# A change to a kernel

A Trainium2 kernel in raw Bass. Each change is traced through the code before it is run; then its result is given, and at the end why.

## The inputs

From the reference program:

~~~python
D_MODEL = 1024
BATCH = 1
SEQ = 512
DEPTH = 1
HEAD_DIM = 64
D_MIX = D_MODEL
A_HEADS = D_MIX // 2 // HEAD_DIM
A_KV = A_HEADS // 4
B_HEADS = D_MIX // 2 // HEAD_DIM
B_KV = B_HEADS // 4
D_A = A_HEADS * HEAD_DIM
D_B = B_HEADS * HEAD_DIM
KV_A = A_KV * HEAD_DIM
KV_B = B_KV * HEAD_DIM
N_HEADS_TOTAL = A_HEADS + B_HEADS
SWA_WINDOW = 128
ATTN_BLOCK = 128
CMP_LEN = 32
CMP_STRIDE = 16
CMP_HIDDEN = 256
SEL_LEN = 64
SEL_TOPK = 16
NSA_WINDOW = 512
NSA_Q_CHUNK = 32
N_NSA_BRANCHES = 3
N_BUCKETS = 32
MAX_DISTANCE = 128
FORCE_BONUS = 1e4
EPS = 1e-6
PROJ_SIZES = (D_A, KV_A, KV_A, D_A,
              D_B, KV_B, KV_B, KV_B, KV_B, KV_B, KV_B, D_B, B_HEADS * N_NSA_BRANCHES)
D_PROJ = sum(PROJ_SIZES)
CONV_WIDTH = D_MODEL
CONV_K = 3
RET_HEADS = 4
RET_QK_DIM = D_MODEL // RET_HEADS
RET_V_DIM = 2 * RET_QK_DIM
RET_QK = RET_HEADS * RET_QK_DIM
RET_V = RET_HEADS * RET_V_DIM
CHUNK = 128
ROPE_BASE = 10000.0
D_FF = -(-8 * D_MODEL // (3 * 256)) * 256
def setup_inputs(seed=0):
    out = dict(first_inputs(seed))
    for name, value in second_inputs(seed + 1).items():
        if name != "x":
            out[name + "_2"] = value
    return out
def setup_inputs(seed=0):
    import zlib
    import numpy as np
    out = dict(_drawn_inputs(seed))
    spreads = {}
    factors = {'b_ada': 8.0,
     'norm_gain': 3.95,
     'b_nsa_gate': 8.0,
     'q_gain_a': 8.0,
     'k_gain_a': 8.0,
     'sinks': 32.564,
     'q_gain_b': 8.0,
     'k_gain_cmp': 8.0,
     'k_gain_sel': 8.0,
     'k_gain_win': 8.0,
     'cmp_pos_k': 8.0,
     'w_cmp_k1': 3.727,
     'w_cmp_k2': 3.877,
     'rel_bias': 2.795,
     'g_ret_2': 14.527,
     'g_ffn_2': 5.334}
    for name, (base, spread) in spreads.items():
        noise = np.random.default_rng([zlib.crc32(name.encode()), seed]).standard_normal(out[name].shape)
        drawn = base * np.exp(spread * noise) if base else spread * noise
        out[name] = __import__('jax').numpy.asarray(drawn.astype(out[name].dtype))
    for name, factor in factors.items():
        out[name] = (out[name] * factor).astype(out[name].dtype)
    return out
~~~

## The kernel

This version passes the check below. Parts that the changes do not touch are left out, as marked.

~~~python
from contextlib import ExitStack
import numpy as np
import concourse.bass as bass
from concourse import mybir
F32 = mybir.dt.float32
F32R = mybir.dt.float32r
ACT = mybir.ActivationFunctionType
ALU = mybir.AluOpType
AX = mybir.AxisListType.X
P = 128
S = 512
NI = S // P
D = 1024
KT = D // P
SLOTS = 4
AHEAD = 2
HD = 64
EPS = 1e-6
BIG = 1e30
LINE = 384
NC_PAD = 32
# ... lines 22 to 24 left out
D_FF = 2816
FT = D_FF // P
KC, VC, KA, VA, KS, VS, KW, VW, QA, QB, ZA, ZB = 0, 1, 2, 3, 4, 5, 6, 7, 8, 12, 16, 20
IN_COLS = [1792, 1920, 512, 640, 2048, 2176, 2304, 2432]
Q_COLS = [0, 1280]
Z_COLS = [768, 2560]
GB_COL = 3072
GA_COL, GR_COL = 9216, 10240
# ... lines 33 to 42 stand in the diff
NORM_GROUPS = [(0, 4), (4, 8), (8, 11)]
BCAST_AT = {19: (0, 1, 2), 20: (3, 4, 5), 21: (6, 7, 8), 22: (9, 10)}
NORM_O = [O_WO, O_O, O_DOWN]
RS_BANK = [4, 5, 6, 4]
# ... lines 47 to 53 left out
        self.i, self.branch = divmod(self.group, 3)
# ... lines 55 to 57 left out
        self.width = P * blocks
        self.first_block = self.i + 1 - blocks
# ... lines 60 to 64 left out
class Own:
    def __init__(self, eng, sem):
        self.eng, self.sem, self.base, self.n, self.it, self.per = eng, sem, 0, 0, None, 0
# ... lines 68 to 71 left out
    def wait(self):
        v = self.base + self.n
        self.eng.wait_ge(self.sem, v if self.it is None else self.it * self.per + v)
    def begin(self, it, per, first=0):
        self.base += self.n
        self.n, self.it, self.per = 0, it, per
# ... lines 78 to 82 left out
        self.n, self.it = 0, None
def at(it, per, base):
    return base if it is None else it * per + base
def hybrid_block(nc, x, c, w_ada, b_ada, norm_gain, w_in, b_nsa_gate, q_gain_a, k_gain_a, sinks,
# ... lines 87 to 92 left out
    with ExitStack() as stack:
        KB = 1024
        BASE = 16512
        def sb(name, shape, kb, dt=F32):
            return nc.alloc_sbuf_tensor_at(name, shape, dt, offset=BASE + int(kb * KB))
# ... lines 98 to 103 left out
        def const(name, shape, dt=F32):
            t = sb(name, shape, c_at[0] / KB, dt)
            c_at[0] += (int(np.prod(shape[1:])) * 4 + 31) // 32 * 32
            return t
# ... lines 108 to 117 left out
        gains = const("gains", [P, 6])
        line_far = const("bias_far", [P, 8])
        nsink = const("sinks_negated", [P, 8])
        gate_bias = const("gate_bias", [P, 24])
        gates = const("branch_gates", [P, NI, 24])
        sumsq = const("sum_squares", [P, NI])
        msq = const("mean_squares", [P, NI])
        rstd = const("rstd", [P, NI])
# ... lines 126 to 131 stand in the diff
        cmask = const("compressed_mask", [P, NI, NC_PAD])
        cmin = const("compressed_min", [P, 2, 16])
        cden = const("compressed_sum", [P, 2, 16])
        ccoef = const("compressed_coefficient", [P, NI, 8])
        w2k = sb("w_cmp_k2_twice", [P, 2, 2, HD], 56)
        w2v = sb("w_cmp_v2", [P, 2, HD], 57)
        vbd = const("v_compressed_diagonal", [P, 2, 4 * HD])
# ... lines 139 to 149 left out
        R = 60
        x_t = sb("x_t", [P, KT, S], R + 131)
        x_tok = sb("x_tok", [P, NI, D], R)
        t_h = sb("t_h", [P, KT, S], R)
        ada = sb("w_ada_shift_scale", [P, KT, 2048], R + 16)
# ... lines 155 to 161 stand in the diff
        sqx = sb("sqx", [P, D], R + 83)
        onehot = sb("onehot", [33, 2, LINE], R + 87)
        band_a = sb("band_a", [P, 8, 256], R)
        band_b = sb("band_b", [P, 8, S], R + 8)
        w1 = sb("w_cmp1", [P, CMP_T, 256], R + 24)
        shifted = sb("shifted", [P, 2, S], R + 40)
        xp = sb("cmp_in", [P, CMP_T, 2, NC_PAD], R + 44)
# ... lines 169 to 177 stand in the diff
        pt = sb("probs_t", [P, 2, S], R + 28)
        ob = sb("out_b", [P, NI, S], R + 32)
        oa = sb("out_a", [P, S], R + 40)
        o_tmp = sb("out_tmp", [P, S], R + 42)
        y_f = sb("y_f", [P, 2, NI, P], R + 44)
        y_hi = sb("y_hi", [P, KT, S], R + 48, F32R)
        y_lo = sb("y_lo", [P, KT, S], R + 64, F32R)
# ... lines 185 to 231 left out
        act_lo = sb("act_lo", [P, FT, S], R + 44, F32R)
        y_out = sb("y_out", [P, KT, S], R + 99)
        out_tok = sb("out_tok", [P, NI, D], R)
        ps = nc.alloc_psum_tensor("ps", [P, 8, S], F32)
        raw_in = [sem(f"raw_in{s}") for s in range(SLOTS)]
        raw_in2 = [sem(f"raw_in2_{s}") for s in range(SLOTS)]
        hi_done, lo_done = sem("hi_done"), sem("lo_done")
# ... lines 239 to 247 stand in the diff
                 "spill_done lgexp_done delta_done af_done ah_done al_done "
                 "lgt_done strip_done rot_done qkh_done qkl_done vtr_mm vh_done vl_done rs_mm pm_done ph_done pl_done rpv_mm "
                 "hsum_done mu_mm sub_done hsq_done hssq_done rst_mm rms2_done rrs_done rbc_mm val_done rh_done rl_done "
                 "back_in pool_own2 ob_done decay_done hpair_done ret_ev far_done mg_done mh_done ml_done prod_done fh_done fl_done fin_mm fin_a fin_d out_done").split()
# ... lines 252 to 261 stand in the diff
            if first and o >= 4:
# ... lines 263 to 273 stand in the diff
            mm.then_inc(unit_done, 1)
        def act_convert(act, it, per, u, kts=KT):
            slot = u % SLOTS
            act.wait_ge(raw_in[slot], at(it, 4 * per, 16 * (u // SLOTS + 1)))
            if u < U_PAIRED:
                act.wait_ge(raw_in2[slot], at(it, 4 * per, 16 * (u // SLOTS + 1)))
            if u >= SLOTS:
                act.wait_ge(unit_done, at(it, per, u - 3))
            act.activation(whi[:, slot, 0:kts], raw[:, slot, 0:kts], ACT.Copy).then_inc(hi_done, 1)
        def dve_convert(dve, it, per, u, kts=KT):
            slot = u % SLOTS
            dve.wait_ge(hi_done, at(it, per, u + 1))
            nc.vector.tensor_tensor(wlo[:, slot, 0:kts], raw[:, slot, 0:kts], whi[:, slot, 0:kts].bitcast(F32),
                                    ALU.subtract).then_inc(lo_done, 1)
        def act_out(act, it, per, u, dst, o, func, scale=1.0):
            count = at(it, per, u + 1)
            apart(act, it)
            act.wait_ge(unit_done, count)
            act.activation(dst, ps[:, o % 4], func, scale=scale).then_inc(evac, 1)
# ... lines 293 to 301 left out
        w_in_v = w_in[0].rearrange("(k p) n -> p k n", p=P)
# ... lines 303 to 313 left out
        def _(sp):
            def rows(dst, first, src):
                sp.dma_start(dst[first:first + src.shape[0], :], src).then_inc(m["vec_in"], 16)
# ... lines 317 to 330 left out
            sp.dma_start(x_tok[:], x[0].rearrange("(i p) d -> p i d", p=P)).then_inc(m["x_in"], 16)
            for k in range(KT):
                sp.dma_start(ada[:, k], w_ada_v[:, k, 0:2048]).then_inc(ada_in[k // 2], 16)
            def load(it, per, u, src, kts=KT):
                slot = u % SLOTS
                if u >= SLOTS:
                    converted = at(it, per, u - 3)
                    apart(sp, it)
                    sp.wait_ge(hi_done, converted)
                    sp.wait_ge(lo_done, converted)
                sp.dma_start(raw[:, slot, 0:kts], src).then_inc(raw_in[slot], 16)
            def load_pair(u, dst, dst2, src, src2):
                if u >= SLOTS:
                    sp.wait_ge(hi_done, u - 3)
                    sp.wait_ge(lo_done, u - 3)
                sp.dma_start(dst, src).then_inc(raw_in[u % SLOTS], 16)
                sp.dma_start(dst2, src2).then_inc(raw_in2[u % SLOTS], 16)
            def load_halves(u, cut):
                r, w = raw[:, u % SLOTS], w_in_v[:, :, cut:cut + P]
# ... lines 350 to 356 stand in the diff
                load_halves(u, IN_COLS[u])
            for u in range(8, 16):
                a = Q_COLS[(u - 8) // 4] + (u % 4) * HD
                r = raw[:, u % SLOTS]
                load_pair(u, r[:, :, 0:HD], r[:, :, HD:P], w_in_v[:, :, a:a + HD],
                          w_in_v[:, :, a + 4 * HD:a + 5 * HD])
            for u in range(16, 24):
                a = Z_COLS[(u - 16) // 4] + (u % 4) * P
                if u < U_PAIRED:
# ... lines 366 to 371 stand in the diff
                for k in range(4):
                    load(it, 4, U_WO + k, w_out_v[:, :, wide(it * 512 + k * P)])
            with sp.Fori(0, 2) as it:
                for t in range(4):
                    for n, off in enumerate((0, 2048, 1024)):
                        load(it, 12, U_CONV + 3 * t + n, w_in2_v[:, :, wide(it * 512 + off + t * P)])
            with sp.Fori(0, 4) as it:
# ... lines 379 to 396 left out
            with sp.Fori(0, 2) as it:
                for k in range(8):
                    half = k % 2
# ... lines 400 to 407 left out
            with sp.Fori(0, 2) as it:
                for k in range(12):
                    t, part = divmod(k, 3)
                    kts = KT if part < 2 else FT - 2 * KT
                    load(it, 12, U_DOWN + k, w_d_v[:, 8 * part:8 * part + kts, wide(it * 512 + t * P)], kts)
            for i in range(NI):
                sp.wait_ge(m["fin_a"], i + 1)
                sp.wait_ge(m["fin_d"], i + 1)
                sp.dma_start(out[0].rearrange("(i p) d -> p i d", p=P)[:, i], out_tok[:, i]).then_inc(m["out_done"], 16)
            sp.wait_ge(m["out_done"], 16 * NI)
        @block.gpsimd
        def _(pool):
# ... lines 420 to 437 left out
            own(g.affine_select(out=half_sel[:, 0:1], in_=half_sel[:, 0:1], compare_op=ALU.is_ge, fill=0.0,
                                base=HD - 1, pattern=[[0, 1]], channel_multiplier=-1))
            own(g.affine_select(out=half_sel[:, 1:2], in_=half_sel[:, 1:2], compare_op=ALU.is_ge, fill=0.0,
                                base=-HD, pattern=[[0, 1]], channel_multiplier=1))
# ... lines 442 to 446 left out
            g.memset(ones1[:], 1.0).then_inc(m["consts"], 1)
# ... lines 448 to 451 left out
            pool.wait_ge(m["line_ev"], 16)
            pool.dma_start(line_dram, line[:]).then_inc(m["line_out"], 16)
            pool.wait_ge(m["line_out"], 16)
# ... lines 455 to 457 left out
            pool.dma_start(band_b[:, :, 256:512],
                           bass.AP(line_dram.tensor, 8 * LINE + 127, skew)).then_inc(m["band_in"], 16)
            for n, (w, t) in enumerate(((w_cmp_k1, KC), (w_cmp_v1, VC))):
# ... lines 461 to 463 left out
                pool.wait_ge(evac, t + 1)
                if n:
                    pool.wait_ge(m["xp_done"], 1)
                for half in range(2):
                    for l in range(2):
                        pool.dma_start(shifted[HD * l:HD * l + HD, half, 0:S - l],
                                       proj[HD * half:HD * half + HD, t, l:S]).then_inc(m["sh_in"], 16)
                if n == 0:
                    hrs = 0
                    for a, b in NORM_GROUPS:
                        hrs += 1
                        if hrs == 2:
                            pool.wait_ge(m["kms_done"], 1)
                            rsqrt(kc_rs[0:NC_PAD, :], kc_ms[0:NC_PAD, :], 2, NC_PAD).then_inc(m["krs_done"], 1)
                        pool.wait_ge(m["hms_done"], hrs)
                        rsqrt(rstd_h[:, 8 * a:8 * b], msq_h[:, 8 * a:8 * b], 8 * (b - a)).then_inc(m["hrs_done"], 1)
            def norm_rs(q):
                pool.wait_ge(nrm["ms_done"], q + 1)
                rsqrt(rstd[:], msq[:], NI).then_inc(nrm["rs_done"], 1)
            norm_rs(0)
            pool.dma_start(cos_t[:], rope_cos).then_inc(m["tab_in"], 16)
            pool.dma_start(sin_t[:], rope_sin).then_inc(m["tab_in"], 16)
            pool.wait_ge(nrm["t_done"], KT)
            pool.dma_start(x1_dram, x_t[:]).then_inc(m["spill_done"], 16)
            pool.wait_ge(m["al_done"], 8)
# ... lines 489 to 513 left out
            pool.wait_ge(m["rl_done"], 16)
# ... lines 515 to 518 left out
        def _(act):
            a = nc.scalar
            act.wait_ge(m["x_in"], 16)
            for i in range(NI):
                if i:
                    act.wait_ge(m["sumsq_done"], i)
                a.activation(sqx[:], x_tok[:, i], ACT.Square, accum_out=sumsq[:, i:i + 1]).then_inc(m["sumsq_done"], 1)
            act.wait_ge(m["col_done"], 1)
            a.activation(csilu[:], col[:, V_C:V_C + 8], ACT.Silu).then_inc(m["csilu_done"], 1)
            for k in range(KT):
                act.wait_ge(m["x_tr"], k + 1)
                a.activation(x_t[:, k], ps[:, k % 4], ACT.Copy).then_inc(m["x_ev"], 1)
            for h in range(16):
                act.wait_ge(m["line_mm"], h + 1)
# ... lines 533 to 543 stand in the diff
                a.activation(h_hi[:, k], t_h[:, k], ACT.Identity, bias=mod[:, k:k + 1]).then_inc(m["hh_done"], 1)
            for n in range(4):
                act_convert(act, None, 0, n + AHEAD)
                act_out(act, None, 0, n, proj[:, n], n, ACT.Copy)
# ... lines 548 to 552 left out
            def square(t):
                if t >= 4:
                    act.wait_ge(m["st_mm"], t - 3)
                else:
                    act.wait_ge(evac, NORM_TILES[t] + 1)
                a.activation(proj[:, 20 + t % 4], proj[:, NORM_TILES[t]], ACT.Square).then_inc(m["sq_done"], 1)
            for n in range(16, 24):
                act_convert(act, None, 0, n + AHEAD)
                if n == 20:
                    act.wait_ge(m["st_mm"], 11)
# ... lines 563 to 569 left out
                if n == 17:
                    act.wait_ge(m["c2_mm"], 1)
                    for g in range(2):
                        half = slice(g * HD, (g + 1) * HD)
                        a.activation(kcmp[half, :], ps[half, 7, 128 + 32 * g:160 + 32 * g], ACT.Copy).then_inc(m["kc_ev"], 1)
                    act.wait_ge(m["kc_ev"], 2)
                    a.activation(kc_sq[:], kcmp[:], ACT.Square).then_inc(m["kcsq_done"], 1)
                if n == 21:
                    act.wait_ge(m["c1_mm"], 2)
                    for t in range(2):
# ... lines 580 to 585 stand in the diff
            act.wait_ge(m["gb_add"], 1)
            a.activation(gates[:], gates[:], ACT.Sigmoid).then_inc(m["gb_done"], 1)
            act.wait_ge(m["csub_done"], 1)
            a.activation(sc[:], sc[:], ACT.Exp, scale=-1.0).then_inc(m["cexp_done"], 1)
            act.wait_ge(m["ctr_mm"], 1)
            a.activation(pt[:, 0], ps[:, 2], ACT.Copy).then_inc(m["cpt_a"], 1)
            for s in range(STEPS):
# ... lines 593 to 602 left out
                if 0 <= t < N_ATT and t % 2 == 1:
# ... lines 604 to 607 left out
                    a.activation(pt[:, 1, 0:w], ps[:, 3, 0:w], ACT.Copy).then_inc(m["pt_a"], 1)
# ... lines 609 to 613 left out
                if i is not None:
                    for half in range(2):
                        act.wait_ge(m["yf_done"], 2 * i + half + 1)
                        a.activation(y_hi[:, 4 * half:4 * half + 4, i * P:(i + 1) * P], y_f[:, half],
                                     ACT.Copy).then_inc(m["yh_done"], 1)
            def out_and_square(it, per, u, per_o, o, q, t, scale):
# ... lines 620 to 622 left out
                act.wait_ge(nrm["x_done"], count)
                a.activation(t[:, 2 + o % 2], tile_of(x_t, it, per_o, o - NORM_O[q]), ACT.Square).then_inc(nrm["xsq_done"], 1)
            def round_norm(q, dst, t):
                for k in range(KT):
                    act.wait_ge(nrm["t_done"], q * KT + k + 1)
                    a.activation(dst[:, k], t[:, k], ACT.Copy).then_inc(nrm["h_done"], 1)
# ... lines 629 to 635 left out
            with act.Fori(0, 2) as it:
                for t in range(4):
# ... lines 638 to 643 left out
                    a.activation(tile_of(a_hi, it, 4, t), tt[:, t % 2], ACT.Copy).then_inc(m["ah_done"], 1)
# ... lines 645 to 651 left out
            with act.Fori(0, RET_HEADS) as it:
                def p_round(j):
                    act.wait_ge(m["pm_done"], at(it, 4, j + 1))
                    a.activation(p_hi[:, j], p_f[:, j % 2], ACT.Copy).then_inc(m["ph_done"], 1)
                def v_round(t):
                    act.wait_ge(m["vtr_mm"], at(it, 4, t + 1))
                    a.activation(v_hi[:, :, t * P:(t + 1) * P],
                                 ps[:, 4 + t].rearrange("p (j e) -> p j e", j=NI), ACT.Copy).then_inc(m["vh_done"], 1)
                for k in range(8):
# ... lines 661 to 666 left out
                    if k in (3, 5):
                        dst = q_hi if k == 3 else k_hi
                        act.wait_ge(m["rot_done"], at(it, 2, (k - 1) // 2))
                        for t in range(2):
                            a.activation(dst[:, t], rot_o[:, t], ACT.Copy).then_inc(m["qkh_done"], 1)
# ... lines 672 to 677 left out
                for t in range(4):
# ... lines 679 to 681 left out
                    a.activation(tile_of(ret, it, 4, t), ps[:, PV_BANK[t]], ACT.Copy).then_inc(m["ret_ev"], 1)
            with act.Fori(0, 2) as it:
                for k in range(12):
# ... lines 685 to 698 left out
                    if n == 5:
                        for t in range(4):
# ... lines 701 to 703 left out
                            a.activation(tile_of(ret_hi, it, 8, 4 * hh + t), (val2, val3)[t % 2][:],
                                         ACT.Copy).then_inc(m["rh_done"], 1)
            with act.Fori(0, 2) as it:
                for k in range(8):
                    act_convert(act, it, 8, U_YR + k + AHEAD)
                    if k % 2:
# ... lines 710 to 713 left out
                        a.activation(tile_of(m_hi, it, 4, k // 2), mg_t[:], ACT.Copy).then_inc(m["mh_done"], 1)
# ... lines 715 to 719 left out
            with act.Fori(0, FT // 2) as it:
                for t in range(2):
# ... lines 722 to 728 left out
                    a.activation(tile_of(act_hi, it, 2, t), tt[:, 4], ACT.Copy).then_inc(m["fh_done"], 1)
            for k in range(24):
                t, part = divmod(k, 3)
# ... lines 732 to 735 left out
            for i in range(NI):
                act.wait_ge(m["fin_mm"], 2 * i + 2)
                a.activation(out_tok[:, i, 512:1024], ps[:, 2 * (i % 2) + 1], ACT.Copy).then_inc(m["fin_a"], 1)
        @block.vector
        def _(dve):
            v = nc.vector
            own = Own(dve, m["dve_own"])
            dve.wait_ge(m["col_t"], 1)
# ... lines 744 to 747 left out
            v.tensor_scalar(gains[:, 2:6], col[:, V_GAIN + 2:V_GAIN + 6], -1.0, None, ALU.mult).then_inc(m["col_done"], 1)
            dve.wait_ge(m["csilu_done"], 1)
            for k in range(KT):
# ... lines 751 to 762 left out
                if k == 1:
                    dve.wait_ge(m["sumsq_done"], NI)
# ... lines 765 to 774 left out
            dve.wait_ge(m["x_ev"], KT)
# ... lines 776 to 779 left out
            for k in range(KT):
                dve.wait_ge(m["hh_done"], k + 1)
                v.scalar_tensor_tensor(out=h_lo[:, k], in0=t_h[:, k], scalar=mod[:, k:k + 1], in1=h_hi[:, k].bitcast(F32),
# ... lines 783 to 790 stand in the diff
                for k in (2 * n, 2 * n + 1):
                    if k == 0:
                        own(v.tensor_scalar(acc_g[:], ada_g[:, 0], csilu[:, 0:1], None, ALU.mult))
# ... lines 794 to 804 left out
            def cmp_input(n):
# ... lines 806 to 811 left out
                for half in range(2):
                    src = bass.AP(shifted[:].tensor, shifted[:, half, 0:1].offset,
                                  [list(shifted[:].ap[0]), [2, CMP_T], [16, NC_PAD - 1]])
                    pos = pos_col[:, n * CMP_T:(n + 1) * CMP_T].unsqueeze(2).to_broadcast([P, CMP_T, NC_PAD - 1])
                    ins = v.tensor_tensor(xp[:, :, half, 0:NC_PAD - 1], src, pos, ALU.add)
                    if half == 0:
                        own(ins)
                    else:
                        ins.then_inc(m["xp_done"], 1)
            def head_norm(t):
# ... lines 822 to 827 stand in the diff
            dve.wait_ge(m["band_in"], 32)
            dve.wait_ge(m["far_done"], 1)
            v.tensor_copy(band_b[:, :, 0:256], line_far[:].unsqueeze(2).to_broadcast([P, 8, 256])).then_inc(m["band_fill"], 1)
            for n in range(16, 24):
                dve_convert(dve, None, 0, n + AHEAD)
# ... lines 833 to 835 left out
                if n < 19:
                    a, b = NORM_GROUPS[n - 16]
                    dve.wait_ge(m["st_mm"], b)
                    v.tensor_scalar(msq_h[:, 8 * a:8 * b], ps[:, 4, 8 * a:8 * b], EPS, None, ALU.add).then_inc(m["hms_done"], 1)
                if n == 17:
                    dve.wait_ge(m["kst_mm"], 1)
# ... lines 842 to 852 stand in the diff
                    dve.wait_ge(m["c2_mm"], 2)
                    own.wait()
                    for g in range(2):
                        for j in range(4):
# ... lines 857 to 872 stand in the diff
            own(v.tensor_reduce(cmin[:].rearrange("p g q -> p (g q)"), flat, AX, ALU.min))
            own.wait()
            own(v.tensor_scalar(cmin[:], cmin[:], BIG / 10, None, ALU.min))
            own.wait()
            v.tensor_tensor(flat, flat, cmin[:].rearrange("p g q -> p (g q)").unsqueeze(2).to_broadcast([P, 32, NC_PAD]),
                            ALU.subtract).then_inc(m["csub_done"], 1)
# ... lines 879 to 885 left out
            dve.wait_ge(m["gb_done"], 1)
# ... lines 887 to 892 left out
            for i in range(NI):
                dve.wait_ge(m["co_mm"], i + 1)
                v.tensor_tensor(ob[:, i].rearrange("p (h d) -> p h d", h=8),
                                ps[:, 4 + i].rearrange("p (h d) -> p h d", h=8),
                                ccoef[:, i].unsqueeze(2).to_broadcast([P, 8, HD]), ALU.mult).then_inc(m["co_done"], 1)
            dve.wait_ge(m["co_done"], NI)
            for s in range(STEPS):
                if s < N_ATT:
                    u = att(s)
                    G = s // 8
# ... lines 903 to 911 left out
                    if s % 8 == 7 and u.branch == 0:
                        dve.wait_ge(m["s_bias"], s + 1)
                        v.tensor_tensor(sink_arg[:].rearrange("p (g j) -> p j g", g=2),
                                        row_min[:, G % 2].rearrange("p (j g) -> p j g", g=2),
                                        nsink[:].rearrange("p (g j) -> p j g", g=2), ALU.subtract).then_inc(m["arg_done"], 1)
# ... lines 917 to 923 left out
                if s % 8 == 1 and s > 8:
                    G = s // 8 - 1
                    i, branch = divmod(G, 3)
# ... lines 927 to 942 left out
                    ins = v.tensor_tensor(dst[:].rearrange("p (h d) -> p h d", h=8), heads,
                                          cf.unsqueeze(2).to_broadcast([P, 8, HD]), ALU.mult).then_inc(m["comb_done"], 1)
# ... lines 945 to 948 left out
                if i is not None:
                    for half in range(2):
                        dve.wait_ge(m["ytr_mm"], i + 1)
                        if i:
                            dve.wait_ge(m["yl_done"], 2 * i - 1 + half)
                        z = (ZA, ZB)[half]
                        v.tensor_tensor(y_f[:, half], ps[:, 6 + half].rearrange("p (t d) -> p t d", t=4),
                                        proj[:, z:z + 4, i * P:(i + 1) * P], ALU.mult).then_inc(m["yf_done"], 1)
                    for half in range(2):
                        dve.wait_ge(m["yh_done"], 2 * i + half + 1)
                        rows = slice(4 * half, 4 * half + 4)
                        v.tensor_tensor(y_lo[:, rows, i * P:(i + 1) * P], y_f[:, half],
                                        y_hi[:, rows, i * P:(i + 1) * P].bitcast(F32), ALU.subtract).then_inc(m["yl_done"], 1)
            def residual(it, per, o, q, t, x_of):
                dve.wait_ge(evac, at(it, per, o + 1))
                n = o - NORM_O[q]
                v.tensor_tensor(tile_of(x_t, it, per, n), t[:, o % 2], tile_of(x_of, it, per, n),
                                ALU.add).then_inc(nrm["x_done"], 1)
                dve.wait_ge(nrm["xsq_done"], at(it, per, q * KT + n + 1))
                if n or it is not None:
                    dve.wait_ge(nrm["ss_done"], at(it, per, q * (KT + 1) + n + 1))
                v.tensor_tensor(t[:, 4], t[:, 4], t[:, 2 + o % 2], ALU.add).then_inc(nrm["ss_done"], 1)
            def norm(q, gain, t, lo, hi, gap=None):
                dve.wait_ge(nrm["nst_mm"], q + 1)
                v.tensor_scalar(msq[:], ps[:, 4, 0:NI], 1.0 / D, EPS, ALU.mult, ALU.add).then_inc(nrm["ms_done"], 1)
                dve.wait_ge(nrm["nbc_mm"], q + 1)
# ... lines 975 to 980 left out
                        v.tensor_tensor(lo[:, k], t[:, k], hi[:, k].bitcast(F32), ALU.subtract).then_inc(nrm["l_done"], 1)
# ... lines 982 to 1133 left out
                                            tile_of(ret_hi, it, 8, 4 * hh + t).bitcast(F32), ALU.subtract).then_inc(m["rl_done"], 1)
# ... lines 1135 to 1181 left out
            for k in range(24):
                t, part = divmod(k, 3)
# ... lines 1184 to 1192 left out
        def _(pe):
            def trans(dst, src, parts=P):
                return pe.transpose(dst, src, ident[0:parts, 0:parts])
            def blk(i):
                return slice(i * P, (i + 1) * P)
# ... lines 1198 to 1202 left out
            pe.wait_ge(m["consts"], 1)
            pe.wait_ge(m["vec_in"], VEC_DMAS * 16)
            trans(ps[:, 7, 0:N_VEC], vec[0:N_VEC, :], N_VEC)
            trans(ps[:, 7, P:P + 2 * CMP_T], vec2[:], 2 * CMP_T).then_inc(m["col_t"], 1)
            pe.wait_ge(m["x_in"], 16)
            for k in range(KT):
                if k >= 4:
                    pe.wait_ge(m["x_ev"], k - 3)
                for i in range(NI):
                    mm = trans(ps[:, k % 4, blk(i)], x_tok[:, i, blk(k)])
                mm.then_inc(m["x_tr"], 1)
            pe.wait_ge(m["onehot_in"], 32)
            pe.wait_ge(m["pool_own"], 1)
            for h in range(16):
                if h >= 3:
                    pe.wait_ge(m["line_ev"], h - 2)
                pe.matmul(ps[:, 4 + h % 3, 0:LINE], rel[:, h:h + 1].to_broadcast([33, P]), onehot[:, h // 8],
                          start=True, stop=True).then_inc(m["line_mm"], 1)
            pe.wait_ge(m["line_ev"], 16)
# ... lines 1222 to 1233 left out
            for n in range(4):
                pe_unit(pe, None, 0, n, 0, n, h_hi, h_lo, hi_sem=m["hh_done"] if n == 0 else None,
                        lo_sem=m["hl_done"] if n == 0 else None)
# ... lines 1237 to 1241 left out
            def head_stats(t):
                pe.wait_ge(m["sq_done"], t + 1)
# ... lines 1244 to 1246 left out
                mm.then_inc(m["st_mm"], 1)
# ... lines 1248 to 1256 left out
            for n in range(16, 24):
                pe_unit(pe, None, 0, n, 0, n, h_hi, h_lo)
                if n < 19:
                    if n > 16:
                        pe.wait_ge(m["hms_done"], n - 16)
# ... lines 1262 to 1271 left out
                if n == 17:
                    pe.wait_ge(m["kcsq_done"], 1)
                    pe.matmul(ps[0:NC_PAD, 7, 448:450], kc_sq[:], half_sel[:], start=True, stop=True).then_inc(m["kst_mm"], 1)
# ... lines 1275 to 1279 left out
                for t in BCAST_AT.get(n, ()):
                    group = [a <= t < b for a, b in NORM_GROUPS].index(True)
                    pe.wait_ge(m["hrs_done"], group + 1)
                    if t >= 2:
                        pe.wait_ge(m["qk_done"], t - 1)
                    for i in range(NI):
                        for g in range(2):
                            n_h = 8 * t + 2 * i + g
                            mm = row_on_half(g, 5 + t % 2, blk(i), rstd_h[:, n_h:n_h + 1])
                    mm.then_inc(m["bc_mm"], 1)
# ... lines 1290 to 1296 stand in the diff
                    for g in range(2):
                        for t in range(2):
                            mm = pe.matmul(ps[:, 7, 320 + HD * g:384 + HD * g],
# ... lines 1300 to 1302 left out
            pe.wait_ge(m["qk_done"], len(NORM_TILES))
            for n, t in enumerate((VA, VS, VW)):
                if n == 2:
                    pe.wait_ge(m["vbd_done"], 8)
# ... lines 1307 to 1328 stand in the diff
                for i in range(NI):
                    mm = trans(ps[:, 2 + g, blk(i)], sc[:, g, blk(i)])
            mm.then_inc(m["ctr_mm"], 1)
            pe.wait_ge(m["cpt_a"], 1)
            pe.wait_ge(m["cpt_d"], 1)
            pe.wait_ge(m["gb_add"], 1)
            pe.wait_ge(m["vt_ev"], 3)
            for i in range(NI):
                for g in range(2):
                    mm = pe.matmul(ps[:, 4 + i, 256 * g:256 * g + 256], pt[:, g, blk(i)], vbd[:, g], start=True, stop=True)
                mm.then_inc(m["co_mm"], 1)
            for s in range(STEPS):
                if s < N_ATT:
# ... lines 1342 to 1351 stand in the diff
                    pe.wait_ge(m["s_exp"], t + 1)
                    if t == 0:
                        pe.wait_ge(m["ctr_mm"], 1)
                    if t >= 2:
                        pe.wait_ge(m["pt_a" if t % 2 else "pt_d"], t // 2)
                    for b in range(att(t).width // P):
                        mm = trans(ps[:, 2 + t % 2, blk(b)], sc[:, t % 2, blk(b)])
# ... lines 1359 to 1374 left out
                if i is not None:
# ... lines 1376 to 1379 left out
                    for half, o in enumerate((oa, ob[:, i])):
                        for b in range(4):
                            mm = trans(ps[:, 6 + half, blk(b)], o[:, blk(b)])
                    mm.then_inc(m["ytr_mm"], 1)
            def norm(q, t, scratch):
                pe.wait_ge(nrm["ss_done"], q * (KT + 1) + KT + 1)
                for i in range(NI):
                    mm = pe.matmul(ps[:, 4, i:i + 1], scratch[:, 4, blk(i)], ones1[:], start=True, stop=True)
# ... lines 1388 to 1411 stand in the diff
                    for j in range(NI):
                        mm = trans(ps[:, 4 + t, blk(j)], v_t[:, t % 2, blk(j)])
                    mm.then_inc(m["vtr_mm"], 1)
                def scores(j):
                    for n, (k, q) in enumerate(((k_hi, q_hi), (k_lo, q_hi), (k_hi, q_lo))):
# ... lines 1417 to 1439 left out
            with pe.Fori(0, 2) as it:
                for k in range(12):
# ... lines 1442 to 1446 left out
                    if n == 2:
                        pe.wait_ge(m["hssq_done"], at(it, 2, hh + 1))
                        column_sums(5, head_ssq, NI).then_inc(m["rst_mm"], 1)
# ... lines 1450 to 1478 stand in the diff
                if i >= 2:
                    pe.wait_ge(m["fin_d"], i - 1)
                    pe.wait_ge(m["fin_a"], i - 1)
                for half in range(2):
                    for k in range(4):
                        mm = trans(ps[:, 2 * (i % 2) + half, blk(k)], y_out[:, 4 * half + k, blk(i)])
# ... lines 1485 to 1527 left out
~~~

## The check

Each version is built for the chip and then run in the instruction-level simulator with its race detector on. The run must end, and the outputs must be finite and agree with the reference within bounds. A version can fail by a data race, a semaphore race, a deadlock, NaN or inf, wrong values, a read of memory that it has not written, or a refusal by the build. The simulator fills memory that was never written with NaN and refuses most reads of bytes that still belong to an earlier tile. The race detector takes semaphore waits and drains, with what follows from them, as order. Queue order serves between TensorE's matmuls and transposes, except in the row-tile case below; on another engine it does not order a compute instruction's write after an earlier compute instruction's read, whatever the distance. It also counts as data races, when nothing orders them, two engines on one PSUM bank and 32-partition quadrant, reads included; two matmuls from different row tiles of one tiling mode into one bank and quadrant; and two Pool instructions in which different Q7 cores both read or both write the same 16 partitions, the cores being counted from each operand's start partition. A wait on an engine's compute instruction covers its earlier compute instructions. Most reads of SBUF or PSUM bytes last written under another tensor's name are refused, padding included.

## Change 1, to the kernel above

~~~diff
--- before.py
+++ after.py
@@ -33,10 +33,10 @@
 V_C, V_ADA, V_NORM, V_CONV, V_RET, V_MIX, V_FFN, V_FIN, V_GAIN = 0, 8, 32, 40, 64, 80, 88, 96, 104
 N_VEC = 110
 VEC_DMAS = 22
-U_IN, U_Z, U_WO, U_CONV, U_YA, U_QKV, U_GATE, U_YR, U_O, U_FF, U_DOWN = (
-    0, 16, 24, 32, 56, 72, 104, 128, 144, 152, 196)
-O_IN, O_Z, O_WO, O_CONV, O_YA, O_QKV, O_GATE, O_YR, O_O, O_FF, O_DOWN = (
-    0, 16, 24, 32, 56, 72, 104, 128, 136, 144, 188)
+U_IN, U_Z, U_GB, U_WO, U_CONV, U_YA, U_QKV, U_GATE, U_YR, U_O, U_FF, U_DOWN = (
+    0, 16, 24, 25, 33, 57, 73, 105, 129, 145, 153, 197)
+O_IN, O_Z, O_GB, O_WO, O_CONV, O_YA, O_QKV, O_GATE, O_YR, O_O, O_FF, O_DOWN = (
+    0, 16, 24, 25, 33, 57, 73, 105, 129, 137, 145, 189)
 U_PAIRED = 18
 NORM_TILES = [QA, QA + 1, QA + 2, QA + 3, QB, QB + 1, QB + 2, QB + 3, KA, KS, KW]
 NORM_GAINS = [0, 0, 0, 0, 1, 1, 1, 1, 2, 4, 5]
@@ -126,6 +126,7 @@
         msq_h = const("head_mean_squares", [P, 88])
         rstd_h = const("head_rstd", [P, 88])
         kcmp = const("k_compressed", [P, NC_PAD])
+        kcz = const("k_compressed_by_group", [P, 2, NC_PAD])
         kc_sq = const("k_compressed_squared", [P, NC_PAD])
         kc_ms = const("k_compressed_mean_squares", [P, 2])
         kc_rs = const("k_compressed_rstd", [P, 2])
@@ -155,7 +156,7 @@
         ada_g = sb("w_ada_gate", [P, KT, D], R + 95)
         acc = sb("ada_sum", [P, 2048], 40)
         acc_g = sb("ada_sum_gate", [P, D], R + 90)
-        line = sb("bias_lines", [P, 16, LINE], 16)
+        line = sb("bias_lines", [P, 16, LINE], R + 95)
         rel = sb("rel_bias_sb", [33, 16], R + 80)
         vec = sb("vec", [P, P], R + 81)
         vec2 = sb("vec2", [2 * CMP_T, P], R + 82)
@@ -169,9 +170,8 @@
         h_hi = sb("h_hi", [P, KT, S], R + 48, F32R)
         h_lo = sb("h_lo", [P, KT, S], R + 64, F32R)
         proj = sb("proj", [P, 24, S], R + 80)
-        gb_raw = sb("gate_w", [P, KT, 24], R + 128)
-        gb_hi = sb("gate_w_hi", [P, KT, 24], R + 128.75, F32R)
-        gb_lo = sb("gate_w_lo", [P, KT, 24], R + 129.5, F32R)
+        ka0 = sb("k_local_group0", [P, S], R + 128)
+        gb_t = sb("gates_t", [P, S], R + 44)
         hid = sb("cmp_hidden", [P, 2, 64], R + 130.25)
         hid_v = sb("cmp_hidden_v", [P, 2, 2, 4, NC_PAD], R + 24)
         sc = sb("scores_sb", [P, 2, S], R + 24)
@@ -239,9 +239,9 @@
         unit_done = sem("unit_done")
         evac = sem("evac")
         names = ("dve_own pool_own vec_in misc_in x_in adag_in onehot_in line_out band_in w1_in sh_in "
-                 "gbw_in tab_in consts csilu_done col_t col_done x_tr x_ev sumsq_done line_mm line_ev "
+                 "tab_in consts csilu_done col_t col_done x_tr x_ev sumsq_done line_mm line_ev "
                  "rms_in rms_rs rms_bc ada_done mod_mm mod_done th_done hh_done hl_done adag_done modg_mm "
-                 "band_fill sq_done st_mm hms_done hrs_done bc_mm qk_done gb_cv gb_cl gb_mm gb_add gb_done "
+                 "band_fill sq_done st_mm hms_done hrs_done bc_mm qk_done gb_mm gb_add gb_done "
                  "xp_done c1_mm hid_done c2_mm kc_ev kcsq_done kst_mm kms_done krs_done kbc_mm kcmp_done vbd_done "
                  "vt_mm vt_ev cs_mm csub_done cexp_done ctr_mm cpt_d cpt_a co_mm co_done "
                  "s_mm s_bias s_exp t_mm pt_d pt_a pv_mm comb_done arg_done sinkexp_done ytr_mm yf_done yh_done yl_done "
@@ -252,10 +252,11 @@
         m = {n: sem(n) for n in names}
         ada_in = [sem(f"ada_in{k}") for k in range(KT // 2)]
         nrm = {n: sem(n) for n in ("x_done xsq_done ss_done nst_mm ms_done rs_done nbc_mm t_done h_done l_done").split()}
+        k_group0 = (ka0[:], proj[:, KC], proj[:, VC])
         def gate_of(branch):
             return gates[:].rearrange("p i (h b) -> p i h b", b=3)[:, :, :, branch]
         def pe_unit(pe, it, per, u, per_o, o, mov_hi, mov_lo, kts=KT, k0=0, first=True, last=True,
-                    hi_sem=None, lo_sem=None, lo_all=None):
+                    hi_sem=None, lo_sem=None, base=0):
             slot, bank = u % SLOTS, ps[:, o % 4]
             pe.wait_ge(hi_done, at(it, per, u + 1))
             pe.wait_ge(lo_done, at(it, per, u + 1))
@@ -263,11 +264,9 @@
                 pe.wait_ge(evac, at(it, per_o, o - 3))
             passes = ((whi, mov_hi, hi_sem), (wlo, mov_hi, None), (whi, mov_lo, lo_sem))
             for n, (w, mov, ready) in enumerate(passes):
-                if n == 2 and lo_all is not None:
-                    pe.wait_ge(*lo_all)
                 for k in range(kts):
                     if ready is not None:
-                        pe.wait_ge(ready, k + 1)
+                        pe.wait_ge(ready, base + k0 + k + 1)
                     mm = pe.matmul(bank, w[:, slot, k], mov[:, k0 + k],
                                    start=first and n == 0 and k == 0,
                                    stop=last and n == 2 and k == kts - 1)
@@ -350,7 +349,8 @@
                 load_pair(u, r[:, 0:4], r[:, 4:8], w[:, 0:4], w[:, 4:8])
             for u in range(4):
                 load_halves(u, IN_COLS[u])
-            sp.dma_start(gb_raw[:], w_in_v[:, :, GB_COL:GB_COL + 24]).then_inc(m["gbw_in"], 16)
+            sp.wait_ge(m["line_out"], 16)
+            sp.wait_ge(m["far_done"], 1)
             for k in range(0, KT, 4):
                 sp.dma_start(ada_g[:, k:k + 4], w_ada_v[:, k:k + 4, 2048:3072]).then_inc(m["adag_in"], 16)
             for u in range(4, 8):
@@ -366,6 +366,7 @@
                     load_halves(u, a)
                 else:
                     load(None, 0, u, w_in_v[:, :, a:a + P])
+            load(None, 0, U_GB, w_in_v[:, :, GB_COL + 24 - P:GB_COL + 24])
             def wide(n):
                 return bass.ds(n, P)
             with sp.Fori(0, 2) as it:
@@ -533,11 +534,8 @@
                 a.activation(line[:, h], ps[:, 4 + h % 3, 0:LINE], ACT.Copy).then_inc(m["line_ev"], 1)
             act.wait_ge(m["line_ev"], 16)
             a.activation(line_far[:], line[:, 8:16, 0:1].rearrange("p h n -> p (h n)"), ACT.Copy).then_inc(m["far_done"], 1)
-            act.wait_ge(m["line_out"], 16)
             act_convert(act, None, 0, 0)
             act_convert(act, None, 0, 1)
-            act.wait_ge(m["gbw_in"], 16)
-            a.activation(gb_hi[:], gb_raw[:], ACT.Copy).then_inc(m["gb_cv"], 1)
             act.wait_ge(m["mod_done"], 1)
             for k in range(KT):
                 act.wait_ge(m["th_done"], k + 1)
@@ -580,6 +578,8 @@
                         hidden = ps[:, 7, 192 + 64 * t:256 + 64 * t].rearrange("p (g n) -> p g n", g=2)
                         a.activation(hid_v[:, t], hidden.unsqueeze(2).to_broadcast([P, 2, 4, NC_PAD]),
                                      ACT.Silu).then_inc(m["hid_done"], 1)
+            act_convert(act, None, 0, U_GB + AHEAD)
+            act_out(act, None, 0, U_GB, gb_t[:], O_GB, ACT.Copy)
             for n, t in enumerate((VA, VS, VW)):
                 act.wait_ge(m["vt_mm"], n + 1)
                 a.activation(proj[:, t], ps[:, 5 + n], ACT.Copy).then_inc(m["vt_ev"], 1)
@@ -783,8 +783,6 @@
                                        op0=ALU.add, op1=ALU.subtract).then_inc(m["hl_done"], 1)
                 if k < AHEAD:
                     dve_convert(dve, None, 0, k)
-            dve.wait_ge(m["gb_cv"], 1)
-            v.tensor_tensor(gb_lo[:], gb_raw[:], gb_hi[:].bitcast(F32), ALU.subtract).then_inc(m["gb_cl"], 1)
             dve.wait_ge(m["adag_in"], 32)
             for n in range(4):
                 dve_convert(dve, None, 0, n + AHEAD)
@@ -822,6 +820,15 @@
                 dve.wait_ge(m["bc_mm"], t + 1)
                 tile = proj[:, NORM_TILES[t]]
                 g = NORM_GAINS[t]
+                if t >= 8:
+                    low, high = slice(0, HD), slice(HD, P)
+                    own(v.scalar_tensor_tensor(out=k_group0[t - 8][low, :], in0=tile[low, :], scalar=gains[low, g:g + 1],
+                                               in1=ps[low, 5 + t % 2], op0=ALU.mult, op1=ALU.mult))
+                    v.scalar_tensor_tensor(out=tile[high, :], in0=tile[high, :], scalar=gains[high, g:g + 1],
+                                           in1=ps[high, 5 + t % 2], op0=ALU.mult, op1=ALU.mult).then_inc(m["qk_done"], 1)
+                    own.wait()
+                    own(v.memset(tile[low, :], 0.0))
+                    return
                 v.scalar_tensor_tensor(out=tile, in0=tile, scalar=gains[:, g:g + 1], in1=ps[:, 5 + t % 2],
                                        op0=ALU.mult, op1=ALU.mult).then_inc(m["qk_done"], 1)
             cmp_input(0)
@@ -842,11 +849,17 @@
                     v.tensor_scalar(kc_ms[0:NC_PAD, :], ps[0:NC_PAD, 7, 448:450], EPS, None, ALU.add).then_inc(m["kms_done"], 1)
                 if n == 19:
                     dve.wait_ge(m["kbc_mm"], 1)
-                    v.scalar_tensor_tensor(out=kcmp[:], in0=kcmp[:], scalar=gains[:, 3:4], in1=ps[:, 7, 480:512],
-                                           op0=ALU.mult, op1=ALU.mult).then_inc(m["kcmp_done"], 1)
+                    own(v.memset(kcz[:], 0.0))
+                    own.wait()
+                    for g in range(2):
+                        half = slice(g * HD, (g + 1) * HD)
+                        v.scalar_tensor_tensor(out=kcz[half, g], in0=kcmp[half, :], scalar=gains[half, 3:4],
+                                               in1=ps[half, 7, 480:512], op0=ALU.mult, op1=ALU.mult).then_inc(m["kcmp_done"], 1)
                     cmp_input(1)
                 if n == 20:
                     own(v.memset(vbd[:], 0.0))
+                    for k0 in k_group0:
+                        own(v.memset(k0[HD:P, :], 0.0))
                 for t in BCAST_AT.get(n, ()):
                     head_norm(t)
                 if n == 22:
@@ -857,16 +870,17 @@
                             part = slice(32 * j, 32 * j + 32)
                             v.tensor_copy(vbd[part, g, j * HD:(j + 1) * HD],
                                           ps[part, 7, 320 + g * HD:384 + g * HD]).then_inc(m["vbd_done"], 1)
+            dve_convert(dve, None, 0, U_GB + AHEAD)
             dve.wait_ge(m["gb_mm"], 1)
             bias4 = gate_bias[:].unsqueeze(1).to_broadcast([P, NI, 24])
             own.wait()
-            v.tensor_tensor(gates[:], ps[:, 4, 96:192].rearrange("p (i n) -> p i n", i=NI), bias4,
+            v.tensor_tensor(gates[:], ps[:, 4].rearrange("p (i n) -> p i n", i=NI)[:, :, P - 24:P], bias4,
                             ALU.add).then_inc(m["gb_add"], 1)
             dve.wait_ge(m["cs_mm"], 1)
             for g in range(2):
                 for i in range(NI):
                     own(v.tensor_tensor(sc[:, g, i * P:(i + 1) * P].rearrange("p (j n) -> p j n", j=4),
-                                        ps[:, g, i * P:(i + 1) * P].rearrange("p (j n) -> p j n", j=4),
+                                        ps[:, i // 2].rearrange("p (i j g n) -> p i j g n", i=2, j=4, g=2)[:, i % 2, :, g],
                                         cmask[:, i].unsqueeze(1).to_broadcast([P, 4, NC_PAD]), ALU.add))
             own.wait()
             flat = sc[:].rearrange("p g (q n) -> p (g q) n", n=NC_PAD)
@@ -1290,7 +1304,7 @@
                 if n == 21:
                     pe.wait_ge(m["w1_in"], 32)
                     pe.wait_ge(m["xp_done"], 2)
-                    pe.wait_ge(m["kcmp_done"], 1)
+                    pe.wait_ge(m["kcmp_done"], 2)
                     cmp_hidden(1, 192)
                 if n == 22:
                     pe.wait_ge(m["hid_done"], 3)
@@ -1307,22 +1321,17 @@
                 for i in range(NI):
                     mm = trans(ps[:, 5 + n, blk(i)], proj[:, t, blk(i)])
                 mm.then_inc(m["vt_mm"], 1)
-            pe.wait_ge(m["gb_cl"], 1)
+            pe_unit(pe, None, 0, U_GB, 0, O_GB, h_hi, h_lo)
             pe.wait_ge(m["hms_done"], 3)
+            pe.wait_ge(evac, O_GB + 1)
             for i in range(NI):
-                for n, (h, w) in enumerate(((h_hi, gb_hi), (h_lo, gb_hi), (h_hi, gb_lo))):
-                    for k in range(KT):
-                        mm = pe.matmul(ps[:, 4, 96 + 24 * i:120 + 24 * i], h[:, k, blk(i)], w[:, k],
-                                       start=n == 0 and k == 0, stop=n == 2 and k == KT - 1)
+                mm = trans(ps[:, 4, blk(i)], gb_t[:, blk(i)])
             mm.then_inc(m["gb_mm"], 1)
-            pe.wait_ge(evac, U_WO)
             for i in range(NI):
                 for j in range(4):
-                    for g in range(2):
-                        half = slice(g * HD, (g + 1) * HD)
-                        c = i * P + j * NC_PAD
-                        mm = pe.matmul(ps[:, g, c:c + NC_PAD], proj[half, QB + j, blk(i)], kcmp[half, :],
-                                       start=True, stop=True)
+                    c = (i % 2) * 256 + j * 2 * NC_PAD
+                    mm = pe.matmul(ps[:, i // 2, c:c + 2 * NC_PAD], proj[:, QB + j, blk(i)],
+                                   kcz[:].rearrange("p g n -> p (g n)"), start=True, stop=True)
             mm.then_inc(m["cs_mm"], 1)
             pe.wait_ge(m["cexp_done"], 1)
             for g in range(2):
@@ -1342,10 +1351,10 @@
                     u = att(s)
                     if s >= 2:
                         pe.wait_ge(m["s_bias"], s - 1)
-                    half = slice(u.g * HD, (u.g + 1) * HD)
-                    q, k = (QB if u.branch else QA) + u.j, (KA, KS, KW)[u.branch]
-                    pe.matmul(ps[:, s % 2, 0:u.width], proj[half, q, blk(u.i)],
-                              proj[half, k, u.first_block * P:u.first_block * P + u.width],
+                    q = (QB if u.branch else QA) + u.j
+                    keys = proj[:, (KA, KS, KW)[u.branch]] if u.g else k_group0[u.branch]
+                    pe.matmul(ps[:, s % 2, 0:u.width], proj[:, q, blk(u.i)],
+                              keys[:, u.first_block * P:u.first_block * P + u.width],
                               start=True, stop=True).then_inc(m["s_mm"], 1)
                 t = s - 1
                 if 0 <= t < N_ATT:
@@ -1388,24 +1397,20 @@
                 mm.then_inc(nrm["nst_mm"], 1)
                 pe.wait_ge(nrm["rs_done"], q + 1)
                 rows_bc(5).then_inc(nrm["nbc_mm"], 1)
-            pe.wait_ge(m["yh_done"], 2 * NI)
+            pe.wait_ge(m["yl_done"], 2 * NI)
             with pe.Fori(0, 2) as it:
                 for k in range(4):
-                    pe_unit(pe, it, 4, U_WO + k, 4, O_WO + k, y_hi, y_lo,
-                            lo_all=(m["yl_done"], 2 * NI) if k == 0 else None)
+                    pe_unit(pe, it, 4, U_WO + k, 4, O_WO + k, y_hi, y_lo)
             norm(0, t_g, tt)
-            pe.wait_ge(nrm["h_done"], KT)
             with pe.Fori(0, 2) as it:
                 for k in range(12):
                     pe_unit(pe, it, 12, U_CONV + k, 12, O_CONV + k, g_hi, g_lo,
-                            lo_all=(nrm["l_done"], KT) if k == 0 else None)
+                            hi_sem=nrm["h_done"] if k == 0 else None, lo_sem=nrm["l_done"] if k == 0 else None)
             with pe.Fori(0, 4) as it:
                 for t in range(2):
                     pe_unit(pe, it, 4, U_YA + 2 * t, 4, O_YA + 2 * t, g_hi, g_lo)
-                    if t == 0:
-                        pe.wait_ge(m["ah_done"], KT)
                     pe_unit(pe, it, 4, U_YA + 2 * t + 1, 4, O_YA + 2 * t + 1, a_hi, a_lo,
-                            lo_all=(m["al_done"], KT) if t == 0 else None)
+                            hi_sem=m["ah_done"] if t == 0 else None, lo_sem=m["al_done"] if t == 0 else None)
             with pe.Fori(0, RET_HEADS) as it:
                 def v_trans(t):
                     pe.wait_ge(evac, at(it, 8, O_QKV + 5 + t))
@@ -1450,29 +1455,27 @@
                     if n == 4:
                         pe.wait_ge(m["rrs_done"], at(it, 2, hh + 1))
                         rows_bc(6).then_inc(m["rbc_mm"], 1)
-            pe.wait_ge(m["rh_done"], 2 * KT)
             with pe.Fori(0, 2) as it:
                 for k in range(8):
                     half = k % 2
                     pe_unit(pe, it, 8, U_YR + k, 4, O_YR + k // 2, ret_hi, ret_lo, k0=8 * half, first=half == 0,
-                            last=half == 1, lo_all=(m["rl_done"], 2 * KT) if k == 0 else None)
-            pe.wait_ge(m["mh_done"], KT)
+                            last=half == 1, hi_sem=m["rh_done"] if k < 2 else None, lo_sem=m["rl_done"] if k < 2 else None)
             with pe.Fori(0, 2) as it:
                 for k in range(4):
                     pe_unit(pe, it, 4, U_O + k, 4, O_O + k, m_hi, m_lo,
-                            lo_all=(m["ml_done"], KT) if k == 0 else None)
+                            hi_sem=m["mh_done"] if k == 0 else None, lo_sem=m["ml_done"] if k == 0 else None)
             norm(1, t_f, tt_o)
-            pe.wait_ge(nrm["h_done"], KT + KT)
             with pe.Fori(0, FT // 2) as it:
                 for k in range(4):
                     pe_unit(pe, it, 4, U_FF + k, 4, O_FF + k, f_hi, f_lo,
-                            lo_all=(nrm["l_done"], 2 * KT) if k == 0 else None)
-            pe.wait_ge(m["fh_done"], FT)
+                            hi_sem=nrm["h_done"] if k == 0 else None, lo_sem=nrm["l_done"] if k == 0 else None,
+                            base=KT)
             with pe.Fori(0, 2) as it:
                 for k in range(12):
                     t, part = divmod(k, 3)
                     pe_unit(pe, it, 12, U_DOWN + k, 4, O_DOWN + t, act_hi, act_lo, KT if part < 2 else FT - 2 * KT,
-                            8 * part, part == 0, part == 2, lo_all=(m["fl_done"], FT) if k == 0 else None)
+                            8 * part, part == 0, part == 2, hi_sem=m["fh_done"] if k < 3 else None,
+                            lo_sem=m["fl_done"] if k < 3 else None)
             norm(2, None, tt)
             pe.wait_ge(nrm["t_done"], 2 * KT + KT)
             for i in range(NI):
~~~

### Trace

1. Hunks in order.
 - U_/O_ tables gain U_GB = O_GB = 24; all later bases rise by one.
 - `kcz` const is added (256 bytes).
 - `line` moves from 16 to R+95.
 - gate_w tiles go; `ka0` takes R+128 and `gb_t` R+44. Semaphores gbw_in, gb_cv, gb_cl go.
 - `k_group0` is added; pe_unit swaps `lo_all` for `base + k0 + k + 1`.
 - SP: two waits before ada_g, and a load of U_GB.
 - ACT: line_out wait and gate conversion removed, U_GB evacuation added.
 - DVE: gate lo removed; head_norm split for t >= 8; kcz; memsets at n == 20; convert 26; gates read from PSUM at a new layout; cs read likewise.
 - PE: kcmp_done 2, gate unit and transposes, 64-column cs matmuls, full-row scores, per-tile waits in the later loops.

2. Numbering. U: 24, 25 (+8) 33 (+24) 57 (+16) 73 (+32) 105 (+24) 129 (+16) 145 (+8) 153 (+44) 197. O: 129 (+8) 137 (+8) 145 (+44) 189. All sums agree. Loop periods 4, 12, 8 are multiples of 4, so `u % SLOTS` and `o % 4` are the same on every trip. U_GB = 24 uses slot 0 and raw_in 16*7 = 112; units stay consecutive in SP order. The rotation now starts at bank 1 for O_WO = 25. `residual` takes `o % 2` from the same o. PV_BANK and the omitted loop bodies are not visible; the visible fixed banks of later stages are 4 to 7, apart from the final transposes, which follow norm 2.

3. `line`: 16*384*4 = 24576 bytes, R+95 to R+119. Live neighbours: onehot ends at R+90, acc_g at R+94, ada at R+80, x_t starts at R+131. ada_g (R+95 to R+127) lies on it. Can its DMA overtake a reader of line? The readers are the Pool DMA (line_out 16) and line_far (far_done 1); SP waits for both. Does that hang? SP has already issued units 0..3 and ada; line_mm needs x_tr, onehot and rel, none of them behind this point in SP. The lines before Pool's line_out are partly left out, but ACT previously stood behind line_out before its first conversion, so that path needs no converted weight.

4. The removed `act.wait_ge(m["line_out"], 16)` guarded weight buffers over the old line at 16..40. Line is no longer there. ACT's evacuation into proj[0..3] (R+80..88) overlaps rel and onehot, whose PE reads are covered by line_mm 16, which ACT awaited. The removal holds.

5. Gate unit feed. The ACT loop n = 16..23 converts 18..25, then 26 waits unit_done 23, so unit 22, the last user of slot 2, is finished. WO trips then convert from 27. DVE converts 26 after hi_done 27. PE unit 24 needs hi_done 25, lo_done 25 and evac 21. Is there a cycle? PE's VW transpose waits vbd_done 8, done by DVE at n == 22; vt_ev is not needed before unit 24, so ACT may sit in act_out for U_GB. DVE reaches gb_mm only after lo_done 27. No cycle forms.

6. gb_t, R+44..46, lies over xp (R+44..48). xp's last reader is cmp_hidden(1) on PE; ACT waited c1_mm 2 at n == 21 and now unit_done 25. PE waits evac 25 before transposing, and y_f is written only after ytr_mm. Bank 4 held head statistics; hms_done 3 covers DVE's reads. Columns 2968..3095 put the gates in rows 104..127; the transpose puts them in columns 104..127 of each block, matching `P - 24:P`. gb_add precedes co_mm into bank 4.

7. kcz. The memset is followed by own.wait, then two writes to disjoint halves, each incrementing kcmp_done; PE waits for 2 before bank 7 is reused. Operands start at partition 0 or 64 together. kcmp itself came from ACT and is ordered through kcsq, kst, kms, krs and kbc.
 cs: c = (i%2)*256 + 64j, the largest ends at 512, banks 0 and 1. Unit 24 used bank 0 and evac 25 was awaited. Block-diagonal rhs gives columns g*32+n; the DVE view 2*4*2*32 = 512 indexed `[:, i % 2, :, g]` has shape [P, 4, 32]. i = 3: bank 1, second half, correct.

8. k_group0: KA to ka0, KS to proj[KC], KW to proj[VC]. May the n == 20 memset of KC and VC race with Pool's shifted DMAs? DVE ran cmp_input(1) at n == 19, which consumes the VC-shifted data; its wait lines are left out. All eight DMAs precede that data, so a full sh_in count covers the reads. KC and VC are not NORM_TILES, and square scratch is proj 20..23. High halves are zeroed at n == 20, low halves written at t = 8 (n = 21), 9 and 10 (n = 22); every byte is written before PE reads. ka0 ends at R+130, below hid at R+130.25.

9. head_norm for t >= 8: does memset of tile[low] overtake the op reading it? own.wait follows the low operation and closes it. qk_done still totals 11, and since it hangs on the later high operation it also covers the low PSUM read. The memset for t = 10 follows qk_done 11; is it ordered before PE's scores? PE waits cexp_done, after csub_done, which DVE issues later than that memset. Scores: group 0 has zero high keys, group 1 zero low keys, so K = 128 gives the same dot products. Sizes and alignment are legal.

10. PE loops. WO: yl_done 8 implies yh_done 8.
 - CONV k=0: h_done and l_done 1..8 in the first and third pass; later units follow on PE.
 - YA: ah_done, al_done 1..8 at t = 0.
 - YR: k=0 waits 1..8, k=1 with k0 = 8 waits 9..16; rh_done rises in tile order.
 - O: 1..8. FF: base 8 gives 9..16.
 - DOWN: parts wait 1..8, 9..16, 17..22, and FT = 22.
 Does an early start release anyone too soon? Bank o's evac needs all of its parts, hence all waits. On the second trip the constant waits are already met. pe_unit with `lo_all` no longer appears in printed calls.

11. Early DOWN or YR units write banks 0..3 after evac o-3, while the printed norm and head-sum work uses 4, 5 and 6. At WO, banks 1, 2, 3, 0 were last read by DVE and ACT before yl_done and yh_done, so they are free.

12. Const growth is 256 bytes; the total cannot be formed. Nothing printed fails. The riskiest new access is the zeroing of proj[KC] and proj[VC] over the shift DMAs, closed by the position of `cmp_input(1)` before n == 20. Residual risk lies in unseen banks, the const limit and unseen tensors near R+128. The forecast is that the check is passed.

Verdict before the run: it passes the check (chance of passing: 80 in 100).

### Result

The version passed the check.

## Why change 1 passed

A near version failed with a data race:

~~~text
RaceCondition: Single-core race (core 0)
WRITE(w_ada_gate_98) without proper synchronization with prior op READ(bias_lines_101) which is Activation instruction #30, but this WRITE is only synchronized with Activation instructions through #29. The current op is SDMA packets on HWDGE queue of SP (qSPDynamicHW) engines 0,1,2,3,4,5,6,7,8,9,10,11,12,13,14,15 (#39 on engine 0).
Prior Instruction I-1338 : ACT Activation wait:S[line_ev]>=16 out=[dt.float32@bias_far_63_set:[[8, 128], [1, 8]]] in=[dt.float32@bias_lines_101_set+3072:[[6144, 128], [384, 8]], 0, 1, 0] func=ActivationFunctionType.Copy  update:S[far_done]++1
[cut]
~~~

From that version to this one:

~~~diff
--- before.py
+++ after.py
@@ -351,4 +351,5 @@
                 load_halves(u, IN_COLS[u])
             sp.wait_ge(m["line_out"], 16)
+            sp.wait_ge(m["far_done"], 1)
             for k in range(0, KT, 4):
                 sp.dma_start(ada_g[:, k:k + 4], w_ada_v[:, k:k + 4, 2048:3072]).then_inc(m["adag_in"], 16)
@@ -1397,9 +1398,8 @@
                 pe.wait_ge(nrm["rs_done"], q + 1)
                 rows_bc(5).then_inc(nrm["nbc_mm"], 1)
-            pe.wait_ge(m["yh_done"], 2 * NI)
+            pe.wait_ge(m["yl_done"], 2 * NI)
             with pe.Fori(0, 2) as it:
                 for k in range(4):
-                    pe_unit(pe, it, 4, U_WO + k, 4, O_WO + k, y_hi, y_lo,
-                            lo_sem=m["yl_done"] if k == 0 else None)
+                    pe_unit(pe, it, 4, U_WO + k, 4, O_WO + k, y_hi, y_lo)
             norm(0, t_g, tt)
             with pe.Fori(0, 2) as it:
~~~

The tightest place is where `line` and `ada_g` now share bytes. `line` moved to R+95 and takes 16*384*4 = 24576 bytes, up to R+119; `ada_g` covers R+95 to R+127. Three sorts of access to `line` must end before the `ada_g` DMAs write: the 16 ACT copies into it, the Pool DMA to `line_dram`, and the ACT copy into `line_far`.

`sp.wait_ge(m["line_out"], 16)` covers the first two, because Pool waits for `line_ev` 16 before its DMA. It does not cover the third. The `line_far` copy starts from the same `line_ev` 16, beside the DMA, so nothing in the DMA's completion says that the copy has finished. The near version had only that wait. Its message names this pair: a WRITE of `w_ada_gate` against the ACT read of `bias_lines` at +3072 (8*384, head 8), Activation #30, with order only through #29.

`sp.wait_ge(m["far_done"], 1)` adds the missing order, since `far_done` is incremented by that very copy. The other hunk of the repair, the wait for `yl_done` 8 before the WO loop, does not touch this pair: it orders the writes of `y_lo` before PE reads them, and the message does not report on it. In the kernel before the change `line` stood at 16 to 40, clear of `ada_g`, so the pair did not exist.

The deciding rule is from the code and the message: the overwriter must be ordered after every reader, here by waits of SP that cover each one. The Trainium skill's overview also calls unsynced concurrent access to one memory a real hazard. A chip run of either version is not run.

The trace in hindsight. The forecast was right. Step 3 decided it: it gave `line` 24576 bytes, named both readers, "the Pool DMA (line_out 16) and line_far (far_done 1)", and noted that SP waits for both. Step 12 put the greatest risk in zeroing proj[KC] and proj[VC], while the near run failed at the overlap that step 3 had closed. Steps 3, 4, 8 and 11 rested partly on left-out lines: Pool's path to line_out, the weight buffers' addresses, the waits in `cmp_input`, and the last readers of the banks. The pass settles, for the simulator, the doubts about those, the constant space and the tensors near R+128.

To carry over. When a buffer moves onto bytes that a later DMA fills, list every reader of the old contents and find a wait by the DMA's issuer that covers each one; a reader that starts from the same semaphore as a reader on another engine is not covered by that other's completion, unless the other has also waited for it.
